# A change to a kernel

A Trainium2 kernel in raw Bass. Each change is traced through the code before it is run; then its result is given, and at the end why.

## The inputs

From the reference program:

~~~python
D_MODEL = 1024
BATCH = 1
SEQ = 512
DEPTH = 2
GRID_W = 64
CTX_LEN = 256
HEAD_DIM = 64
ROPE_BASE = 10000.0
EPS = 1e-6
NEG_INF = -1e30
ATTN_SCALE = HEAD_DIM ** -0.5
Q_BLOCK = 128
CHUNK = 128
A_GROUPS = 4
A_GROUP_DIM = 128
A_WIDTH = A_GROUPS * A_GROUP_DIM
B_HEADS = 4
B_QK_WIDTH = 2 * B_HEADS * HEAD_DIM
B_V_DIM = 2 * HEAD_DIM
B_V_WIDTH = B_HEADS * B_V_DIM
KV_START = 2 * A_WIDTH + B_QK_WIDTH
EVEN_IN = 2 * A_WIDTH + 2 * B_QK_WIDTH + B_V_WIDTH
EVEN_OUT = A_WIDTH + B_V_WIDTH
C_HEADS = 16
C_KV_HEADS = 4
C_GROUP = C_HEADS // C_KV_HEADS
WINDOW = 128
C_Q_WIDTH = C_HEADS * HEAD_DIM
C_KV_WIDTH = C_KV_HEADS * HEAD_DIM
C_IN = C_Q_WIDTH + 2 * C_KV_WIDTH
FFN_HIDDEN = ((8 * D_MODEL + 3 * 256 - 1) // (3 * 256)) * 256
N_EVEN = (DEPTH + 1) // 2
N_ODD = DEPTH // 2
N_MIXERS = 2
EXPAND = 2
D_INNER = EXPAND * D_MODEL
HG_HEAD_DIM = 128
HG_HEADS = D_INNER // HG_HEAD_DIM
HG_CHUNK = 32
N_HG_LAYERS = (DEPTH + 1) // 2
MLA_NOPE_DIM = 128
MLA_ROPE_DIM = 64
def setup_inputs(seed=0):
    out = dict(first_inputs(seed))
    for name, value in second_inputs(seed + 1).items():
        if name != "x":
            out[name + "_2"] = value
    return out
def setup_inputs(seed=0):
    import zlib
    import numpy as np
    out = dict(_drawn_inputs(seed))
    spreads = {}
    factors = {'norm1_g': 8.0,
     'norm2_g': 6.494,
     'sgu_b': 3.498,
     'diff_lq1': 200.0,
     'diff_lk1': 4.092,
     'diff_lq2': 4.177,
     'diff_subln_g': 8.0,
     'odd_sink': 8.0,
     'final_g': 2.7,
     'mla_qa_norm_2': 3.384,
     'ada_b_2': 3.043}
    for name, (base, spread) in spreads.items():
        noise = np.random.default_rng([zlib.crc32(name.encode()), seed]).standard_normal(out[name].shape)
        drawn = base * np.exp(spread * noise) if base else spread * noise
        out[name] = __import__('jax').numpy.asarray(drawn.astype(out[name].dtype))
    for name, factor in factors.items():
        out[name] = (out[name] * factor).astype(out[name].dtype)
    return out
~~~

## The kernel

This version passes the check below. Parts that the changes do not touch are left out, as marked.

~~~python
from contextlib import ExitStack
import math
import concourse.bass as bass
from concourse import mybir
F32 = mybir.dt.float32
F32R = mybir.dt.float32r
U8 = mybir.dt.uint8
BF16 = mybir.dt.bfloat16
ALU = mybir.AluOpType
ACT = mybir.ActivationFunctionType
AX_X = mybir.AxisListType.X
P = 128
D = 1024
DC = D // P
LAT, CTX = 512, 256
T = LAT + CTX
NT = T // P
QT = LAT // P
HID = 2816
HC = HID // P
EPS = 1e-6
HEAD = 64
SCALE = HEAD ** -0.5
LAM_INIT = 0.8 - 0.6 * math.exp(0.0)
HEADS = 16
MLA_SCALE = (128 + 64) ** -0.5
# ... lines 27 to 45 left out
PLAN_A = [("even_out", 2, 4), ("ffn_in0", 11, 4), ("ffn_out0", 2, 12),
          ("odd", 1, 12), ("odd_out", 2, 4), ("ffn_in1", 11, 4), ("ffn_out1", 2, 12),
          ("hg_out", 2, 8), ("mla_low", 1, 4), ("mla", 8, 4), ("mla_out", 2, 8)]
PLAN_B = [("even", 4, 5), ("hg", 16, 5)]
# ... lines 50 to 56 left out
    at, out = 0, {}
# ... lines 58 to 64 left out
COUNT = {name: (iters, per) for name, iters, per in PLAN_A + PLAN_B}
MOD = {}
for _l in range(2):
    for _i, _name in enumerate(("sh1", "sc1", "g1", "sh2", "sc2", "g2")):
        MOD[_name, _l] = 48 * _l + 8 * _i
    for _i, _name in enumerate(("sh", "sc", "gt")):
        MOD[_name, _l] = 96 + 24 * _l + 8 * _i
def build(nc, streamA, streamB, streamC, x_in, ctx2_in, smalls_in, consts_in, lvl_in, sgu_in, out):
    with ExitStack() as ctx:
# ... lines 74 to 76 left out
        def sem(name):
            if name not in sems:
                sems[name] = ctx.enter_context(nc.semaphore(name))
            return sems[name]
# ... lines 81 to 90 left out
        sq = sb("sq", [P, 2, T])
        rstd = sb("rstd", [P, T])
        consts = sb("consts", [P, N_CONST])
        smalls = sb("smalls", [P, N_SMALL])
        mod = sb("mod", [P, 144, 2])
        coef = sb("coef", [P, DC, 2])
# ... lines 97 to 102 left out
        gsq = sb("gsq", [P, DC, 2])
        FREE = 24832
        arena, arena_r = both("arena", [P, FREE])
        ps = ctx.enter_context(nc.psum_tensor("ps", [P, 8, 512], F32))
# ... lines 107 to 109 left out
        def SM(name):
            return smalls[:, SMALL[name][0]:SMALL[name][1]]
        ident, ones = C("ident"), C("ones")
# ... lines 113 to 163 left out
        E = dict(cat=tk(DC, T), u=tk(T), q=tk(T), k=tk(T), vT=tk(T), vvT=tk(T), vtok=tk(NT, P), vvtok=tk(NT, P),
# ... lines 165 to 186 left out
        H = dict(og=tk(HEADS // 2, T), S=tk(2, T), ql=tk(2, T), kl=tk(4, T))
        og_low_at = 16 * T
        H.update(vT=tk(T), A=rstd[:].rearrange("p (n c) -> p n c", c=P))
        HP = [dict(q=tk(T), z=tk(T), P=tk(2, T), k=tk(2, T), v=tk(NT, P)) for _ in range(2)]
# ... lines 191 to 217 left out
        SPLIT = [0, 1, 2, 3, 4, 5, 7]
# ... lines 219 to 226 left out
        FREE_AT, STATS_AT = {}, {}
# ... lines 228 to 237 left out
        def root_done(n):
            return n + 2 if n > 5 else n + 1
# ... lines 240 to 260 left out
        inv = st[:, 32:32 + NT]
        both_inv = st[:, 40:40 + 2 * QT]
        final_sq = sg[:, 0, 0:LAT]
# ... lines 264 to 266 left out
        def rstd_ps(t):
            return psf[:, 6 * 512 + t.start:6 * 512 + t.stop]
# ... lines 269 to 374 left out
        def _(pool):
# ... lines 376 to 415 left out
            pool.wait_ge(sem("hg_o"), HEADS)
# ... lines 417 to 419 left out
            pool.wait_ge(sem("ml_pl"), 8 * HEADS)
            split_A("mla_out")
        @block.tensor
        def _(pe):
# ... lines 424 to 449 left out
            def norm_stats(n):
                width = NORMS[n][4]
                cols = stat_cols(n)
                if n in SUMMED:
                    pe.wait_ge(sem("sq_added"), ADDED[n] + DC - 2)
# ... lines 455 to 463 left out
                    mm.then_inc(sem("stat_done"), 1)
                else:
                    for c in range(DC):
                        pe.wait_ge(sem("sq_ready"), SQ_AT[n] + c + 1)
                        for t in range(width // P):
                            mm = nc.tensor.matmul(cols[:, t:t + 1], sq[:, c % 2, t * P:(t + 1) * P], ones[:, 0:1],
                                                  start=c == 0 and t == 0, stop=c == DC - 1, skip_group_check=True)
                        mm.then_inc(sem("stat_done"), 1)
                pe.wait_ge(sem("rstd_ready"), root_done(n))
                for t in range(width // P):
                    mm = nc.tensor.transpose(rstd_ps(slice(t * P, (t + 1) * P)), inv[:, t:t + 1].broadcast_to([P, P]), ident)
                mm.then_inc(sem("rstd_spread"), 1)
            def context_stats():
                pe.wait_ge(sem("sq_added"), ADDED[4] + 1)
                for t in range(CTX // P):
                    at = LAT + t * P
                    mm = nc.tensor.matmul(ps[:, 5, 2 * QT + t:2 * QT + t + 1], rstd[:, at:at + P], ones[:, 0:1], start=t == 0,
                                          stop=True, skip_group_check=True)
                mm.then_inc(sem("stat_done"), 1)
            def context_spread():
                pe.wait_ge(sem("rstd_ready"), root_done(4))
                for t in range(CTX // P):
                    at = LAT + t * P
                    mm = nc.tensor.transpose(rstd_ps(slice(at, at + P)), inv[:, QT + t:QT + t + 1].broadcast_to([P, P]), ident)
                mm.then_inc(sem("rstd_spread"), 1)
            def both_sums():
                pe.wait_ge(sem("sq_added"), ADDED[5] + DC - 3)
                for i, total in enumerate((final_sq, rstd)):
                    for t in range(QT):
                        nc.tensor.matmul(ps[:, 5, 2 * t + i:2 * t + i + 1], total[:, t * P:(t + 1) * P], ones[:, 0:1],
                                         start=i == 0 and t == 0, stop=False, skip_group_check=True)
            def both_squares(c):
                pe.wait_ge(sem("sq_ready"), SQ_AT[5] + c + 1)
                for t in range(QT):
                    mm = nc.tensor.matmul(ps[:, 5, 2 * t:2 * t + 2], sq[:, c % 2, t * P:(t + 1) * P], gsq[:, c, :], start=False,
                                          stop=c == DC - 1, skip_group_check=True)
                if c == DC - 1:
                    mm.then_inc(sem("stat_done"), 1)
            def both_spread():
                pe.wait_ge(sem("rstd_ready"), root_done(5))
                for t in range(QT):
                    mm = nc.tensor.transpose(rstd_ps(slice(t * P, (t + 1) * P)), both_inv[:, t:t + 1].broadcast_to([P, P]), ident)
                mm.then_inc(sem("rstd_spread"), 1)
            def final_spread():
# ... lines 508 to 510 left out
                mm.then_inc(sem("rstd_spread"), 1)
# ... lines 512 to 527 left out
            def ada_fold(group, bank, col, buf=0):
# ... lines 529 to 532 left out
                mm.then_inc(sem("ada_sum"), 1)
            def out_product(name, width):
                nk, last_slot = OUT[name], COUNT[name][1] - 1
                for g in range(2):
# ... lines 537 to 562 left out
                                block(k, n)
                    for k in range(head, nk - tail):
# ... lines 565 to 574 stand in the diff
                                pe.wait_ge(sem("product_free"), product_free(name, 4 * g + n, 0))
                            block(k, n)
                    for n in range(4 if tail else 0):
                        for k in range(nk - tail, nk):
                            if n == 0:
                                ready(k)
                            if name == "ffn_out1" and n == 3 and k == nk - 1:
                                both_sums()
# ... lines 583 to 589 stand in the diff
                            continue
                        if s == 1:
# ... lines 592 to 599 left out
                        if s == 2 and width == T:
                            pe.wait_ge(sem("ada_copied"), g + 12 * (l + 1) + 1)
# ... lines 602 to 607 stand in the diff
                rows = [slice(half * HEAD, (half + 1) * HEAD) for half in range(2)]
                def group(g):
# ... lines 610 to 612 left out
                    def ahead(s, t0, tn, ks):
                        if t0 == 0 and ks[0] == 0:
                            pe.wait_ge(sem("splitB"), splitB_after(name, g + 1, s))
                        t = slice(t0, t0 + tn)
# ... lines 617 to 638 left out
                    def turn(u):
                        pe.wait_ge(sem("ev_p"), g * 6 + u + 1)
                        if u > 0:
                            pe.wait_ge(sem("ev_pt"), g * 6 + u)
                        for n in range(0 if u < QT else QT, NT):
                            mm = nc.tensor.transpose(psf[:, 4 * 512 + n * P:4 * 512 + (n + 1) * P],
                                                     E["p"][:, 2 * (u % 2), n * P:(n + 1) * P], ident)
                        mm.then_inc(sem("ev_tr2"), 1)
# ... lines 647 to 736 left out
            def odd():
# ... lines 738 to 741 left out
                def values_to_tokens(chunks, at):
                    for i, n in enumerate(chunks):
                        mm = nc.tensor.transpose(psf[:, at + i * P:at + (i + 1) * P], vT[:, n * P:(n + 1) * P], ident)
                    mm.then_inc(sem("od_vtr"), 1)
# ... lines 746 to 839 left out
                def turn(U, h):
                    w = window(U)[4]
                    pe.wait_ge(sem("od_p"), 2 * U + h + 1)
                    if U == 0 and h == 0:
                        pe.wait_ge(sem("od_cp"), od_copied("t0"))
                    else:
                        pe.wait_ge(sem("od_pt"), 2 * U + h)
                    if h == 0 and U:
                        pe.wait_ge(sem("od_out"), U)
                    for n in range((w + CTX) // P):
                        mm = nc.tensor.transpose(psf[:, 4 * 512 + n * P:4 * 512 + (n + 1) * P], O["p"][:, h, n * P:(n + 1) * P], ident)
                    mm.then_inc(sem("od_tr"), 1)
                def values(U):
                    hp, qt, lo, hi, w = window(U)
                    tokens = list(range(lo, hi)) + [QT, QT + 1]
                    pe.wait_ge(sem("od_pt"), 2 * U + 2)
                    if U == 16:
                        pe.wait_ge(sem("od_cp"), od_copied("t1"))
                    for n, c in enumerate(tokens):
                        for h in range(2):
                            mm = nc.tensor.matmul(ps[h * HEAD:(h + 1) * HEAD, 5, P:2 * P],
                                                  vtok[hp // QT][:, c, h * HEAD:(h + 1) * HEAD],
                                                  O["pT"][:, h, n * P:(n + 1) * P], start=n == 0, stop=n == len(tokens) - 1,
                                                  skip_group_check=True)
                    mm.then_inc(sem("od_pv"), 1)
# ... lines 865 to 874 left out
            def hgrn():
                def tile(h, s, bank, ks=range(DC)):
                    split_product_B("hg", h, s, bank, 5, ks)
                def values_to_tokens(h):
                    pe.wait_ge(sem("hg_vT"), h + 1)
                    for n in range(NT):
                        mm = nc.tensor.transpose(psf[:, 1024 + n * P:1024 + (n + 1) * P], H["vT"][:, n * P:(n + 1) * P], ident)
                    mm.then_inc(sem("hg_vtr"), 1)
# ... lines 883 to 893 left out
                def step(h, e, follow, ahead):
                    nxt = h + 1
# ... lines 896 to 904 left out
                    if follow:
                        tile(nxt, 1, 2, second)
# ... lines 907 to 909 left out
                    if follow:
                        pe.wait_ge(sem("hg_q"), nxt + 1)
# ... lines 912 to 919 stand in the diff
                        tile(nxt, 3, 2, first)
                    pairs(h, 4)
                    if follow:
                        tile(nxt, 3, 2, second)
                    pairs(h, 5)
                    if follow:
                        pe.wait_ge(sem("hg_gate"), nxt * 2 + 1)
                        tile(nxt, 4, 0, first)
# ... lines 928 to 942 left out
                    for d in range(2):
                        pe.wait_ge(sem("hg_kt"), h * 2 + d + 1)
                        if d == 0 and follow:
                            pe.wait_ge(sem("hg_gate"), nxt * 2 + 2)
# ... lines 947 to 959 left out
                    if follow:
                        pe.wait_ge(sem("hg_z"), nxt + 1)
# ... lines 962 to 976 left out
                context = slice(LAT, T)
# ... lines 978 to 987 left out
                for k in range(DC):
                    pe.wait_ge(sem("a_ready"), a_before(5) + k + 1)
                    for s in range(2):
                        mm = part(s, [k], 2 * s, slice(0, LAT))
# ... lines 992 to 995 left out
                pe.wait_ge(sem("rstd_ready"), KEPT)
                tile(0, 2, 4)
                values_to_tokens(0)
                tile(0, 3, 6)
                pe.wait_ge(sem("hg_q"), 1)
# ... lines 1001 to 1009 stand in the diff
            def mla():
# ... lines 1011 to 1014 left out
                for t in range(QT):
                    for k in range(2):
                        nc.tensor.matmul(ps[:, 0, t:t + 1], M["qsq"][:, k, t * P:(t + 1) * P], ones[:, 0:1], start=k == 0,
# ... lines 1018 to 1067 left out
                def scores(h, e, at):
                    B = MP[e]
# ... lines 1070 to 1090 left out
                def step(h, e, follow):
                    n = h + 1
                    def turn(u):
                        pe.wait_ge(sem("ml_p"), h * 4 + u + 1)
                        for half in range(2):
                            if u > 0:
                                pe.wait_ge(sem("ml_pl"), (h * 4 + u) * 2 + half - 1)
                            for c in range(3):
                                at = (3 * half + c) * P
                                mm = nc.tensor.transpose(turned(half)[:, c, :], M["p"][:, u % 2, at:at + P], ident)
                            mm.then_inc(sem("ml_tr"), 1)
# ... lines 1102 to 1169 left out
            nc.tensor.matmul(ps[:, 3, 0:2], ones, E["lam"][:, 0:2], start=True, stop=True).then_inc(sem("lam_sum"), 1)
# ... lines 1171 to 1196 left out
        def _(act):
            def ada_copy(group, bank=None, buf=0, folded=None):
                act.wait_ge(sem("readC"), (group + 1) * RC)
                if folded is not None:
                    act.wait_ge(sem("ada_sum"), folded)
                src = ps[:, 5, 256:512] if bank is None else ps[:, bank, 0:256]
                nc.scalar.activation(rows[:, buf, 0:256], src, ACT.Copy).then_inc(sem("ada_copied"), 1)
            def root_table():
                nc.scalar.activation(st[:, 63:64], ones[:, 0:1], ACT.Sqrt)
            def square(n, c, src):
                width = NORMS[n][4]
                if n in SUMMED:
                    dst = rstd[:, 0:width] if c == 0 else sq[:, c % 2, 0:width]
                    if c >= 3:
                        act.wait_ge(sem("sq_added"), ADDED[n] + c - 2)
                else:
# ... lines 1213 to 1218 stand in the diff
                    act.dma_start(x_dram[:, c - 3:c + 1, 0:SPILL[n]], x[:, c - 3:c + 1, 0:SPILL[n]]).then_inc(x_out[c // 4], 16)
            def residual_square(n, c):
# ... lines 1221 to 1232 left out
                    square(n, c, x[:, c, 0:width])
                    spill(n, c)
# ... lines 1235 to 1241 stand in the diff
                norm_root(n)
                norm_bias(n)
            def shifted(n, c):
                m = MODULATED.index(n)
                shift = MOD[NORMS[n][3], NORMS[n][1]]
                if n in SPILL and c % 4 == 0:
                    act.wait_ge(x_out[c // 4], 16 * (SPILLS.index(n) + 1))
                act.wait_ge(sem("scaled"), DC * m + c + 1)
                for t0, tn, v in spans(n):
                    t = slice(t0, t0 + tn)
                    last = nc.scalar.activation((x_r if n in SPLIT else a)[:, c, t], a[:, c, t], ACT.Identity,
                                                bias=mod[:, shift + c, v:v + 1])
                last.then_inc(sem("a_high" if n in SPLIT else "a_ready"), 1)
            def norm_bias(n):
                if n in MODULATED:
                    for c in range(DC):
                        shifted(n, c)
                        if n == 5 and c == 3:
                            act.wait_ge(sem("rstd_spread"), KEPT)
                            nc.scalar.activation(kept, ps[:, 5, :], ACT.Copy).then_inc(sem("rstd_ready"), 1)
# ... lines 1262 to 1267 left out
            def x_back(n):
                w = SPILL[n]
# ... lines 1270 to 1282 stand in the diff
            def out_high(name, p, src):
                g, k = divmod(p, OUT[name])
# ... lines 1285 to 1288 left out
            def even():
                def group(g):
# ... lines 1291 to 1340 left out
                    nc.scalar.activation(E["lstd"], E["lstd"], ACT.Sqrt).then_inc(sem("ev_vstd"), 1)
# ... lines 1342 to 1366 left out
            def odd():
# ... lines 1368 to 1372 left out
                def exps(U):
# ... lines 1374 to 1376 left out
                    for h in range(2):
# ... lines 1378 to 1380 left out
                        nc.scalar.activation(O["p"][:, h, 0:w + CTX], psf[:, at:at + w + CTX], ACT.Exp, bias=st[:, 8 + h:9 + h],
                                             scale=SCALE, accum_out=st[:, 16 + h:17 + h]).then_inc(sem("od_exp"), 1)
# ... lines 1383 to 1388 left out
                def late(U):
                    hp, u = divmod(U, QT)
                    if u == 0 and hp == 2:
                        act.wait_ge(sem("od_vtr"), 2)
                        nc.scalar.activation(vtok[1][:, LAT:T], ps[:, 7, 0:CTX], ACT.Copy).then_inc(sem("od_cp"), 1)
# ... lines 1394 to 1401 left out
                    elif u == 2 and hp == 0:
                        act.wait_ge(sem("od_ctx"), 1)
                        nc.scalar.activation(k[1][:, LAT:T], ps[:, 7, 0:CTX], ACT.Copy).then_inc(sem("od_cp"), 1)
                    elif u == 2 and hp == 1:
                        act.wait_ge(sem("od_ctx"), 2)
                        nc.scalar.activation(vT[:, LAT:T], ps[:, 7, 0:CTX], ACT.Copy).then_inc(sem("od_cp"), 1)
# ... lines 1408 to 1432 left out
                act.dma_start(x[:, :, LAT:T], ctx2_in).then_inc(sem("ctx2_in"), 16)
            def out_finished(name, c):
                if c % 4 < 3:
                    act.wait_ge(sem("out_done"), out_done(name, c))
                else:
                    act.wait_ge(readA, readA_after(name, c // 4, COUNT[name][1] - 1))
            def out_squares(name, src, ready, n):
# ... lines 1440 to 1442 left out
                for p in range(4 if name == "even_out" else 0, 2 * nk):
                    if ready % 2 == 0 and p == nk - 2:
                        act.wait_ge(sem("source_ready"), ready)
# ... lines 1446 to 1455 stand in the diff
                    residual_square(n, c)
                    if n == 5 and c in (5, 6):
# ... lines 1458 to 1482 left out
            def hgrn():
# ... lines 1484 to 1487 left out
                def gate(h, e, d, bank):
# ... lines 1489 to 1491 left out
                    nc.scalar.activation(HP[e]["k"][:, 1 - d, :], src, ACT.Sigmoid, scale=-1.0).then_inc(sem("hg_gate"), 1)
                def bounded(g, e, d):
# ... lines 1494 to 1496 left out
                    nc.scalar.activation(k_, k_, ACT.Copy, scale=oml[:, d, bass.ds(g, 1), e]).then_inc(sem("hg_k"), 1)
                def values(h, e):
                    act.wait_ge(sem("hg_vtr"), h + 1)
                    nc.scalar.activation(HP[e]["v"].rearrange("p a b -> p (a b)"), psf[:, 1024:1024 + T], ACT.Copy) \
                        .then_inc(sem("hg_v"), 1)
# ... lines 1502 to 1505 left out
                def step(g, e, follow, ahead):
                    h, G = g * 2 + e, g + e
                    nxt, B = h + 1, HP[1 - e]
                    if follow:
                        evacuate(nxt, 0, 0, B["q"], ACT.Silu, "hg_q")
# ... lines 1511 to 1518 stand in the diff
                            high(nxt + 1, 0)
                        bounded(G, 1 - e, 1)
                    for d in range(2):
                        act.wait_ge(sem("hg_ktr"), h * 2 + d + 1)
                        nc.scalar.activation(flat(ktok(d))[:, d * P:], psf[:, 3072 - 1024 * d + d * P:3072 - 1024 * d + T], ACT.Copy) \
                            .then_inc(sem("hg_kt"), 1)
                    if follow:
                        evacuate(nxt, 4, 0, B["z"], ACT.Silu, "hg_z")
                        if ahead:
                            high(nxt + 1, 1)
                            high(nxt + 1, 2)
                    act.wait_ge(sem("hg_o"), h + 1)
                    nc.scalar.activation(H["kl"][:, 0, :], psf[:, 3072:3072 + T], ACT.Square).then_inc(sem("hg_osq"), 1)
                    act.wait_ge(sem("hg_inv"), h + 1)
                    nc.scalar.activation(inv[:, 0:NT], inv[:, 0:NT], ACT.Sqrt)
                    act.drain()
                    for n in range(NT):
                        last = nc.scalar.activation(H["kl"][:, 1, n * P:(n + 1) * P], psf[:, 3072 + n * P:3072 + (n + 1) * P],
                                                    ACT.Copy, scale=inv[:, n:n + 1])
                    last.then_inc(sem("hg_on"), 1)
# ... lines 1539 to 1556 left out
            def mla():
# ... lines 1558 to 1564 left out
                nc.scalar.activation(M["root"], M["root"], ACT.Sqrt).then_inc(sem("ml_set_act"), 1)
# ... lines 1566 to 1589 left out
                def exps(h, u):
# ... lines 1591 to 1594 left out
                    nc.scalar.activation(M["p"][:, c, :], psf[:, 1024 * c:1024 * c + T], ACT.Exp, bias=st[:, 8 + c:9 + c],
                                         scale=MLA_SCALE, accum_out=st[:, 16 + c:17 + c]).then_inc(sem("ml_exp"), 1)
                def step(h, e, follow):
                    n = h + 1
                    def copy_p(u):
                        for half in range(2):
                            act.wait_ge(sem("ml_tr"), (h * 4 + u) * 2 + half + 1)
                            nc.scalar.activation(rounded(M["pT"][:, 3 * half:3 * half + 3, u * P:(u + 1) * P]), turned(half), ACT.Copy) \
                                .then_inc(sem("ml_pt"), 1)
                    if follow:
                        weights(n, 1 - e)
                        positional(n, 1 - e)
                    copy_p(0)
                    exps(h, 2)
                    if follow:
                        latent_queries(n, 1 - e)
                    exps(h, 3)
                    copy_p(1)
                    copy_p(2)
                    if follow:
                        rotated(n, 1 - e)
                    copy_p(3)
                    if follow:
                        gate(n, 1 - e)
                    act.wait_ge(sem("ml_oc_done"), h + 1)
                    nc.scalar.activation(M["oc"], ps[:, 6, :], ACT.Copy).then_inc(sem("ml_oc"), 1)
                    if follow:
                        exps(n, 0)
                        exps(n, 1)
# ... lines 1624 to 1674 left out
        def _(dve):
            TT, TS, STT = nc.vector.tensor_tensor, nc.vector.tensor_scalar, nc.vector.scalar_tensor_tensor
            def norm_low(n, c):
                shift = MOD[NORMS[n][3], NORMS[n][1]]
                dve.wait_ge(sem("a_high"), DC * SPLIT.index(n) + c + 1)
                for t0, tn, v in spans(n):
                    t = slice(t0, t0 + tn)
# ... lines 1682 to 1727 stand in the diff
                dve.wait_ge(sem("stat_done"), STATS_AT[n])
# ... lines 1729 to 1735 stand in the diff
                    nc.vector.reciprocal(both_inv, both_inv).then_inc(sem("inv_ready"), 1)
                else:
                    TS(inv[:, 0:nt], stat_cols(n), 1.0 / D, EPS, ALU.mult, ALU.add)
                    dve.drain()
                    nc.vector.reciprocal(inv[:, 0:nt], inv[:, 0:nt]).then_inc(sem("inv_ready"), 1)
                if n == 0:
                    dve.wait_ge(sem("ada_sum"), 4)
                    m, b = ada_places(0, 4, 4)
                    ada_mod(flat(m), flat(b), 2, 0)
# ... lines 1745 to 1751 left out
                dve.wait_ge(sem("rstd_spread"), root_done(n))
                dve.drain()
                def add_back(c):
                    dve.drain()
                    TT(x[:, c, 0:width], x[:, c, 0:width], a[:, c, 0:width], ALU.add).then_inc(sem("x_ready"), 1)
                for c in range(DC):
                    for t0, tn, v in pieces(width):
                        t = slice(t0, t0 + tn)
                        if scale:
                            last = STT(a[:, c, t], x[:, c, t], coef[:, c, v:v + 1], rstd_ps(t), ALU.mult, ALU.mult)
                        else:
                            STT(a[:, c, t], a[:, c, t], coef[:, c, v:v + 1], rstd_ps(t), ALU.mult, ALU.mult)
                    if scale:
                        last.then_inc(sem("scaled"), 1)
                    if n in SPLIT and c >= 1:
                        norm_low(n, c - 1)
                    if n in (6, 8) and c == 0:
                        dve.wait_ge(sem("x_back"), 16 * (6 if n == 6 else 7))
                    if not scale:
                        add_back(c)
                if n in SPLIT:
                    norm_low(n, DC - 1)
            def ada_mod(dst, bias, bank, col):
                TT(dst, ps[:, bank, col:col + dst.shape[1]], bias, ALU.add)
# ... lines 1776 to 1782 stand in the diff
                return m, b
            def out_low(name, p, src):
# ... lines 1785 to 1788 left out
            def residual(name, gate, width, back, n, src):
# ... lines 1790 to 1792 left out
                def add_to_x(c):
# ... lines 1794 to 1797 left out
                    else:
                        dve.wait_ge(readA, readA_after(name, c // 4, COUNT[name][1] - 1))
                    for t0, tn, v in pieces(width):
                        xs, at = x[:, c, t0:t0 + tn], 1024 * (c % 4) + t0
                        last = STT(xs, psf[:, at:at + tn], mod[:, gate + c, v:v + 1], xs, ALU.mult, ALU.add)
# ... lines 1803 to 1810 stand in the diff
                    if 5 <= p - nk < 8:
                        add_square(n, p - nk - 4)
# ... lines 1813 to 1821 left out
            def final_scale(c):
                if c == 0:
                    dve.wait_ge(sem("rstd_ready"), KEPT)
# ... lines 1825 to 1836 left out
            def add_square(n, c):
                width = NORMS[n][4]
# ... lines 1839 to 1853 stand in the diff
                        TT(one(hidden_g[:, :, :, 0:width], g, j), sg[:, j, 0:width],
                           psf[:, (4 * j + 2) * 512:(4 * j + 2) * 512 + width], ALU.mult)
                        if j == 1:
                            dve.wait_ge(sem("ada_sum"), g + 12 * (l + 1) + 1)
# ... lines 1858 to 1863 stand in the diff
                TT(dst, dst, cos, ALU.mult)
            def even():
# ... lines 1866 to 1868 left out
                mod_p, bias_p = ada_places(2, 4)
                def group(g):
                    follow = g < 3
                    vps = psf[:, 3072:3072 + T].rearrange("p (n c) -> p n c", c=P)
                    def maxima(u):
# ... lines 1874 to 1879 left out
                        TS(st[:, 8 + c:10 + c], st[:, c:c + 2], -SCALE, None, ALU.mult).then_inc(sem("ev_mx"), 1)
                    def difference(u):
# ... lines 1882 to 1891 left out
                        STT(p0[:, LAT:T], p1[:, 0:CTX], st[:, 25 + c:26 + c], p0[:, LAT:T], ALU.mult, ALU.add).then_inc(sem("ev_p"), 1)
                    def rope_in(i, dst, bank):
# ... lines 1894 to 1897 left out
                        TT(dst[:, 0:LAT], dst[:, 0:LAT], E["tmp"][:, i, :], ALU.add).then_inc(sem("ev_rope"), 1)
# ... lines 1899 to 1918 left out
                    nc.vector.reciprocal(E["lstd"], E["lstd"]).then_inc(sem("ev_vinv"), 1)
# ... lines 1920 to 1922 left out
                    for n in range(NT):
                        last = TS(E["vtok"][:, n, :], vps[:, n, :], E["mv"][:, n, 0:1], E["lstd"][:, n:n + 1],
                                  ALU.subtract, ALU.mult)
                    last.then_inc(sem("ev_vn"), 1)
# ... lines 1927 to 1939 left out
                    dve.wait_ge(sem("ada_sum"), g * 2 + 6)
# ... lines 1941 to 1960 left out
            def odd():
                for i, name in enumerate(("ident", "maskl", "maskr")):
                    last = nc.vector.tensor_copy(band[:, i, :], C(name))
# ... lines 1964 to 2006 left out
            def hgrn():
# ... lines 2008 to 2049 left out
                def step(g, e, store, follow, ahead=True):
                    hd, B = g * 2 + e, HP[e]
                    nxt = hd + 1
# ... lines 2053 to 2073 left out
                    for i in range(5):
                        for d in range(2):
# ... lines 2076 to 2078 left out
                            add = added(d, n)
# ... lines 2080 to 2122 left out
            def mla():
# ... lines 2124 to 2170 left out
                def step(g, e, follow):
                    h = g * 2 + e
                    n = h + 1
                    def normalise(u):
                        c = u % 2
                        dve.wait_ge(sem("ml_exp"), h * 4 + u + 1)
                        nc.vector.reciprocal(st[:, 24 + c:25 + c], st[:, 16 + c:17 + c])
                        dve.drain()
                        TS(M["p"][:, c, :], M["p"][:, c, :], st[:, 24 + c:25 + c], None, ALU.mult).then_inc(sem("ml_p"), 1)
                    def low(u):
                        at = slice(u * P, (u + 1) * P)
                        for half in range(2):
                            n = slice(3 * half, 3 * half + 3)
                            dve.wait_ge(sem("ml_pt"), (h * 4 + u) * 2 + half + 1)
                            TT(ML["pT"][:, n, at], turned(half), plain(rounded(M["pT"][:, n, at])), ALU.subtract) \
                                .then_inc(sem("ml_pl"), 1)
                    normalise(0)
                    if follow:
                        weights_low(n, 1 - e)
                    normalise(1)
                    maxima(h, 2)
                    maxima(h, 3)
                    low(0)
                    normalise(2)
                    if follow:
                        queries_low(n, 1 - e)
                    normalise(3)
                    low(1)
                    if follow:
                        rope_q(n, 1 - e)
                    low(2)
                    if follow:
                        positional_low(n, 1 - e)
                    low(3)
                    if follow:
                        maxima(n, 0)
                        maxima(n, 1)
                    dve.wait_ge(sem("ml_o"), h + 1)
                    TT(one(og_g, g, e), ps[:, 6, :], MP[e]["z"], ALU.mult).then_inc(sem("ml_free"), 1)
# ... lines 2210 to 2271 left out
def make_consts(np):
# ... lines 2273 to 2291 left out
    inv = np.float32(10000.0) ** (-np.arange(16, dtype=np.float32) / np.float32(16))
# ... lines 2293 to 2372 left out
        for at in (0, HEAD):
# ... lines 2374 to 2394 left out
    for name, src in (("norm1_g", "norm1_g"), ("norm2_g", "norm2_g"), ("norm_pre", "norm_pre_2"), ("norm_post", "norm_post_2")):
# ... lines 2396 to 2420 left out
~~~

## The check

Each version is built for the chip and then run in the instruction-level simulator with its race detector on. The run must end, and the outputs must be finite and agree with the reference within bounds. A version can fail by a data race, a semaphore race, a deadlock, NaN or inf, wrong values, a read of memory that it has not written, or a refusal by the build. The simulator fills memory that was never written with NaN and refuses most reads of bytes that still belong to an earlier tile.

## Change 1, to the kernel above

~~~diff
--- before.py
+++ after.py
@@ -565,10 +565,6 @@
                         if name == "ffn_out1" and g == 0:
                             if k == 2:
                                 ada_fold(35, 7, 256)
-                            if k == 14:
-                                context_stats()
-                            if k == 18:
-                                context_spread()
                         ready(k)
                         for n in range(4):
                             if k == 0:
@@ -583,7 +579,7 @@
                             block(k, n)
             def ffn_in(l, width):
                 name = f"ffn_in{l}"
-                with pe.Fori(0, COUNT[name][0]) as g:
+                def turn(g):
                     for s in range(RA):
                         pe.wait_ge(sem("ffn_up_free" if s % 2 else "ffn_gate_free"), g * 2 + (24 * l + s // 2 + 1))
                         if s == 0:
@@ -602,6 +598,16 @@
                         if s == RA - 1:
                             ada_fold(g + 12 * (l + 1), 7, 256)
                         split_product_A(name, g, s, 2 * s, width, 1 + 2 * l)
+                if l == 0:
+                    with pe.Fori(0, COUNT[name][0]) as g:
+                        turn(g)
+                else:
+                    for g in range(COUNT[name][0]):
+                        turn(g)
+                        if g == 2:
+                            context_stats()
+                        if g == 5:
+                            context_spread()
             def even():
                 name = "even"
                 first, second, whole = range(DC // 2), range(DC // 2, DC), range(DC)
@@ -912,8 +918,8 @@
                         tile(nxt, 2, 0, first)
                     pairs(h, 2)
                     if follow:
+                        values_to_tokens(nxt)
                         tile(nxt, 2, 0, second)
-                        values_to_tokens(nxt)
                     pairs(h, 3)
                     if follow:
                         pe.wait_ge(sem("hg_v"), nxt + 1)
@@ -1001,9 +1007,8 @@
                 tile(0, 4, 0)
                 pe.wait_ge(sem("hg_z"), 1)
                 tile(1, 0, 0)
-                with pe.Fori(0, HEADS // 2 - 1) as g:
-                    for e in range(2):
-                        step(g * 2 + e, e, True, True)
+                for h in range(HEADS - 2):
+                    step(h, h % 2, True, True)
                 step(HEADS - 2, 0, True, False)
                 step(HEADS - 1, 1, False, False)
                 pe.wait_ge(sem("source_ready"), 5)
@@ -1213,6 +1218,8 @@
                     dst = sq[:, c % 2, 0:width]
                     if c >= 2:
                         act.wait_ge(sem("stat_done"), STATS_AT[n] - DC + c - 1)
+                if n == 5 and c == 0:
+                    nc.scalar.activation(final_sq, src, ACT.Square, scale=SM("final_g")[:, 0:1])
                 nc.scalar.activation(dst, src, ACT.Square).then_inc(sem("sq_ready"), 1)
             def spill(n, c):
                 if n in SPILL and c % 4 == 3:
@@ -1235,7 +1242,7 @@
             def norm_root(n):
                 act.wait_ge(sem("inv_ready"), n + 1)
                 r = inv[:, QT:NT] if n == 4 else both_inv if n == 5 else inv[:, 0:NORMS[n][4] // P]
-                nc.scalar.activation(r, r, ACT.Sqrt).then_inc(sem("rstd_ready"), 1)
+                nc.scalar.activation(r, r, ACT.Sqrt, scale=float(D) if n == 5 else 1.0).then_inc(sem("rstd_ready"), 1)
             def norm(n):
                 if n not in FROM_PRODUCT:
                     norm_squares(n)
@@ -1270,13 +1277,24 @@
                 act.dma_start(x[:, :, 0:w], x_dram[:, :, 0:w]).then_inc(sem("x_back"), 16)
             def ffn_in(l, width):
                 name = f"ffn_in{l}"
-                with act.Fori(0, COUNT[name][0]) as g:
+                def turn(g):
                     ada_copy(g + 12 * (l + 1), folded=g + 12 * (l + 1))
                     for j in range(2):
                         act.wait_ge(readA, readA_after(name, g, 2 * j))
                         act.wait_ge(sem("ffn_up_free"), g * 2 + (24 * l + j + 1))
                         nc.scalar.activation(sg[:, j, 0:width], psf[:, 4 * j * 512:4 * j * 512 + width], ACT.Silu) \
                             .then_inc(sem("ffn_gate_free"), 1)
+                if l == 0:
+                    with act.Fori(0, COUNT[name][0]) as g:
+                        turn(g)
+                else:
+                    for g in range(COUNT[name][0]):
+                        turn(g)
+                        if g == 3:
+                            norm_root(4)
+                        if g == 6:
+                            for c in range(DC):
+                                shifted(4, c)
                 act.wait_ge(readA, readA_after(name, COUNT[name][0] - 1, RA - 1))
                 x_back(1 + 2 * l)
                 ada_copy(12 * (l + 1) + COUNT[name][0], folded=12 * (l + 1) + COUNT[name][0])
@@ -1446,10 +1464,6 @@
                     out_high(name, p, src)
                     if p == 4:
                         root_table()
-                    if n == 5 and p == 16:
-                        norm_root(4)
-                    if n == 5 and 21 <= p < 21 + 2 * DC and p % 2:
-                        shifted(4, (p - 21) // 2)
                     if 3 <= p - nk < 7:
                         residual_square(n, p - nk - 3)
                 for c in range(4, DC):
@@ -1511,8 +1525,8 @@
                         high(nxt, 3)
                         evacuate(nxt, 1, 2, H["vT"], ACT.Copy, "hg_vT")
                         high(nxt, 4)
+                        values(nxt, 1 - e)
                         gate(nxt, 1 - e, 0, 0)
-                        values(nxt, 1 - e)
                         bounded(G, 1 - e, 0)
                         gate(nxt, 1 - e, 1, 2)
                         if ahead:
@@ -1682,46 +1696,35 @@
                     last = STT(a_r[:, c, t], a[:, c, t], mod[:, shift + c, v:v + 1], x_r[:, c, t].bitcast(F32),
                                ALU.add, ALU.subtract)
                 last.then_inc(sem("a_ready"), 1)
-            def context(p):
+            def context_squares():
                 t = slice(LAT, T)
-                if p == 0:
-                    nc.vector.memset(gsq[:], 1.0)
+                nc.vector.memset(gsq[:], 1.0)
+                dve.drain()
+                TT(gsq[:, :, 0], SM("final_g"), SM("final_g"), ALU.mult)
+                dve.wait_ge(sem("ctx2_in"), 16)
+                TT(rstd[:, t], x[:, 0, t], x[:, 0, t], ALU.mult)
+                for c in range(1, DC):
+                    TT(sq[:, 0, t], x[:, c, t], x[:, c, t], ALU.mult)
                     dve.drain()
-                    STT(gsq[:, :, 0], SM("final_g"), 1.0 / D, SM("final_g"), ALU.mult, ALU.mult)
-                    dve.wait_ge(sem("ctx2_in"), 16)
-                if 2 <= p < 2 + DC:
-                    c = p - 2
+                    last = TT(rstd[:, t], rstd[:, t], sq[:, 0, t], ALU.add)
                     dve.drain()
-                    if c == 0:
-                        TT(rstd[:, t], x[:, c, t], x[:, c, t], ALU.mult)
-                    else:
-                        TT(sq[:, 0, t], x[:, c, t], x[:, c, t], ALU.mult)
-                        dve.drain()
-                        last = TT(rstd[:, t], rstd[:, t], sq[:, 0, t], ALU.add)
-                        if c == DC - 1:
-                            last.then_inc(sem("sq_added"), 1)
-                if p == 11:
-                    dve.wait_ge(sem("ada_sum"), 36)
-                    m, b = ada_places(35, 1, 4)
-                    ada_mod(m[:, 0, :], b[:, 0, :], 7, 256)
-                if p == 15:
-                    dve.wait_ge(sem("stat_done"), STATS_AT[4])
-                    TS(inv[:, QT:NT], ps[:, 5, 2 * QT:2 * QT + CTX // P], 1.0 / D, EPS, ALU.mult, ALU.add)
-                    dve.drain()
-                    nc.vector.reciprocal(inv[:, QT:NT], inv[:, QT:NT]).then_inc(sem("inv_ready"), 1)
-                    gain = SM("norm_pre")[:, 0:16].rearrange("p (c v) -> p c v", v=2)
-                    m = MOD["sc", 0]
-                    STT(coef[:], mod[:, m:m + DC, :], 1.0, gain, ALU.add, ALU.mult)
-                    dve.drain()
-                    TT(coef[:, :, 0], coef[:, :, 0], SM("final_g"), ALU.mult)
-                if p == 19:
-                    dve.wait_ge(sem("rstd_spread"), root_done(4))
-                if 20 <= p <= 20 + 2 * DC and p % 2 == 0:
-                    c = (p - 20) // 2
-                    if c < DC:
-                        STT(a[:, c, t], x[:, c, t], coef[:, c, 1:2], rstd_ps(t), ALU.mult, ALU.mult).then_inc(sem("scaled"), 1)
-                    if c > 0:
-                        norm_low(4, c - 1)
+                last.then_inc(sem("sq_added"), 1)
+            def context_inverse():
+                dve.wait_ge(sem("stat_done"), STATS_AT[4])
+                TS(inv[:, QT:NT], ps[:, 5, 2 * QT:2 * QT + CTX // P], 1.0 / D, EPS, ALU.mult, ALU.add)
+                dve.drain()
+                nc.vector.reciprocal(inv[:, QT:NT], inv[:, QT:NT]).then_inc(sem("inv_ready"), 1)
+                gain = SM("norm_pre")[:, 0:16].rearrange("p (c v) -> p c v", v=2)
+                m = MOD["sc", 0]
+                STT(coef[:], mod[:, m:m + DC, :], 1.0, gain, ALU.add, ALU.mult)
+                dve.drain()
+                TT(coef[:, :, 0], coef[:, :, 0], SM("final_g"), ALU.mult)
+            def context_scaled():
+                t = slice(LAT, T)
+                dve.wait_ge(sem("rstd_spread"), root_done(4))
+                dve.drain()
+                for c in range(DC):
+                    STT(a[:, c, t], x[:, c, t], coef[:, c, 1:2], rstd_ps(t), ALU.mult, ALU.mult).then_inc(sem("scaled"), 1)
             def norm(n):
                 gains, l, scale, shift, width = NORMS[n]
                 gain = SM(gains)[:, 16 * l:16 * l + 16].rearrange("p (c v) -> p c v", v=2) if scale or shift else None
@@ -1729,7 +1732,7 @@
                 nt = width // P
                 if n == 5:
                     stats = ps[:, 5, 0:2 * QT].rearrange("p (t i) -> p t i", i=2)
-                    TS(both_inv[:, QT:2 * QT], stats[:, :, 1], 1.0 / D, EPS, ALU.mult, ALU.add)
+                    TS(both_inv[:, QT:2 * QT], stats[:, :, 1], EPS * D, None, ALU.add)
                     dve.drain()
                     STT(both_inv[:, 0:QT], both_inv[:, QT:2 * QT], EPS, stats[:, :, 0], ALU.mult, ALU.add)
                     dve.drain()
@@ -1776,7 +1779,7 @@
             def ada_last(l):
                 dve.wait_ge(sem("ada_sum"), 12 * (l + 2))
                 m, b = ada_places(12 * (l + 1) + 11, 1, 4)
-                ada_mod(m[:, 0, :], b[:, 0, :], 4, 0)
+                ada_mod(m[:, 0, :], b[:, 0, :], 7 if l else 4, 256 if l else 0)
             def ada_places(first, n, c=8):
                 m = mod[:, c * first:c * (first + n), :].rearrange("p (g c) v -> p g (c v)", c=c)
                 b = SM("ada_b")[:, 2 * c * first:2 * c * (first + n)].rearrange("p (g c) -> p g c", c=2 * c)
@@ -1803,8 +1806,8 @@
                     last.then_inc(sem("product_free"), 1)
                 for p in range(4 if name == "even_out" else 0, 2 * nk):
                     out_low(name, p, src)
-                    if n == 5:
-                        context(p)
+                    if n == 5 and p == 11:
+                        ada_last(1)
                     if p == nk + 1:
                         for c in range(4):
                             add_to_x(c)
@@ -1839,15 +1842,12 @@
                 dve.wait_ge(sem("sq_ready"), SQ_AT[n] + c + 1)
                 dve.drain()
                 if n == 5:
-                    if c == 1:
-                        TS(final_sq, rstd[:, 0:LAT], gsq[:, 0, 0:1], None, ALU.mult)
-                        dve.drain()
                     STT(final_sq, sq[:, c % 2, 0:LAT], gsq[:, c, 0:1], final_sq, ALU.mult, ALU.add)
                 TT(rstd[:, 0:width], rstd[:, 0:width], sq[:, c % 2, 0:width], ALU.add).then_inc(sem("sq_added"), 1)
             def ffn_in(l, width):
                 name = f"ffn_in{l}"
                 m, b = ada_places(12 * (l + 1), 11, 4)
-                with dve.Fori(0, COUNT[name][0]) as g:
+                def turn(g):
                     for j in range(2):
                         dve.wait_ge(readA, readA_after(name, g, 2 * j + 1))
                         dve.wait_ge(sem("ffn_gate_free"), g * 2 + (24 * l + j + 3))
@@ -1858,6 +1858,20 @@
                             ada_mod(flat(m[:, bass.ds(g, 1), :]), flat(b[:, bass.ds(g, 1), :]), 7, 256)
                         dve.drain()
                         dve.sem_inc(sem("ffn_up_free"), 1)
+                if l == 0:
+                    with dve.Fori(0, COUNT[name][0]) as g:
+                        turn(g)
+                else:
+                    context_squares()
+                    for g in range(COUNT[name][0]):
+                        turn(g)
+                        if g == 3:
+                            context_inverse()
+                        if g == 6:
+                            context_scaled()
+                        if g == 7:
+                            for c in range(DC):
+                                norm_low(4, c)
                 dve.sem_inc(sem("source_ready"), 1)
             def rope(dst, rotated, tmp, cos, sin):
                 TT(tmp, rotated, sin, ALU.mult)
~~~

### Trace

1. Hunks in order.
 - PE `out_product`: `context_stats()` and `context_spread()` leave k == 14 and k == 18 of ffn_out1; `ada_fold(35, 7, 256)` stays.
 - PE `ffn_in`: body becomes `turn(g)`. For l == 1 it is unrolled, with `context_stats()` (bank 5, `sq_added`, `stat_done`) after turn 2 and `context_spread()` (bank 7, `rstd_ready`, `rstd_spread`) after turn 5.
 - PE hgrn: `values_to_tokens(nxt)` moves before the second half of tile 2; the Fori is unrolled.
 - ACT `square`: for n == 5, c == 0 writes `final_sq`. `norm_root`: scale D for n == 5.
 - ACT `ffn_in`: unrolled for l == 1, with `norm_root(4)` after turn 3 and `shifted(4, c)` after turn 6. `out_squares` loses both.
 - ACT hgrn: `values` moves before `gate` d = 0.
 - DVE: `context(p)` becomes `context_squares`, `context_inverse`, `context_scaled`. Norm 5 constants change; `ada_last(1)` now makes the bank 7 col 256 read at p == 11; the `final_sq` seed is gone from `add_square`; `ffn_in` is unrolled for l == 1 with the pieces before turn 0 and after turns 3, 6 and 7.

2. Does the norm 5 arithmetic stay the same? Before: q = S/D + EPS, v = EPS·q + Sg/D. Now the second half holds S + EPS·D = D·q, and the first EPS·D·q + Sg = D·v, because `gsq[:, :, 0]` is now plain g² without 1/D. Reciprocal and `Sqrt` with `scale=float(D)` give sqrt(D/(D·v)) = 1/sqrt(v), and likewise for q. The values agree.

3. Is `final_sq` written before DVE's first read? ACT writes `Square` with per-partition scale g, which is g²x², and the next ACT instruction raises `sq_ready`. `add_square` for c = 1 waits `SQ_AT[n] + 2`, and ACT is strict FIFO, as the Trainium skill's PSUM page states. The buffer is `sg[:, 0, 0:LAT]`, whose last readers are the ffn_in1 multiplies on DVE; ACT reaches c = 0 only after products made from their result. That closes.

4. hgrn order. PE `values_to_tokens(nxt)` writes psf 1024..1791, banks 2 and 3, after `hg_vT >= nxt + 1`, which ACT raises on evacuating bank 2. ACT `values` then waits `hg_vtr >= nxt + 1`, no longer after the bank 0 gate. PE needs nothing from `gate` before it, and tile 3 into bank 2 still follows `pe.wait_ge(sem("hg_v"), nxt + 1)`. No cycle. The unrolled heads 0..13 pass plain integers, as the two tail calls do.

5. Do the new waits in ffn_in1 form a cycle? DVE `context_squares` waits `ctx2_in` 16, from a DMA at the end of an earlier ACT function, then raises `sq_added` before turn 0. PE takes it after turn 2. DVE after turn 3 waits `stat_done`. ACT after turn 3 waits `inv_ready` 5. PE after turn 5 waits `rstd_ready`, `root_done(4)` = 5. DVE after turn 6 waits `rstd_spread`, ACT after turn 6 waits `scaled`, DVE after turn 7 waits `a_high`. Each wait looks at an earlier turn, or the same turn of an engine that does not wait back. No deadlock.

6. Bytes of the context columns. `a[:, c, LAT:T]`, `x[:, c, LAT:T]`, `rstd[:, LAT:T]` and `sq[:, 0, LAT:T]` lie outside width LAT, which ffn_in1 uses, and `x_back(3)` comes after the loop. `shifted(4, c)` overwrites x only after `scaled`, so DVE's read is over.

7. Bank 7 after turn 6: can `ada_fold` of turn 7 meet DVE's eight `rstd_ps` reads? `ffn_up_free` for g = 7, s = 3 is 14 + 24 + 2 = 40, reached at the end of DVE turn 6, before `context_scaled`, so it does not order them. But ACT's `ada_copy(31)` stands behind `shifted(4, 0..7)`, which wait for all eight `scaled`. If the fold waits for that copy (its lines 529 to 532 are left out), the read comes first. The fold multiplies the copied rows, so such a wait is expected.

8. Bank 7 after turn 5: can `context_spread` meet DVE's `ada_mod(..., 7, 256)` of turn 5?
 - PE, turn 5, s = 3: `ada_fold(29, 7, 256)`, then `split_product_A(name, 5, 3, 6, ...)` into bank 6, then `context_spread()`.
 - Its only wait is `rstd_ready >= 5`, raised by ACT after turn 3, hence already met or met without regard to DVE turn 5.
 - It writes `rstd_ps(slice(at, at + P))` with at = 512 and 640: psf 3584..3839, which is bank 7, columns 0..255, all 128 partitions.
 - DVE, turn 5, j = 1: waits `readA_after(name, 5, 3)`, which the s = 3 product's end allows, multiplies from bank 6, waits `ada_sum >= 5 + 24 + 1 = 30`, then `ada_mod` reads `ps[:, 7, 256:...]`.
 - The read's completion reaches PE only through `ffn_up_free`, raised after it. That value is 26 + 10 + 2 = 38, and PE first waits for it in turn 6 (12 + 24 + 2 = 38), after the spread.
 So nothing orders the transposes against the read.

9. Are disjoint columns a defence? The Trainium skill's PSUM page says that two engines on one bank and quadrant at once collide, disjoint columns included. The kernel's own rule agrees: `if s == 2 and width == T:` waits `ada_copied` before writing bank 5, though the gate takes columns 0..255 and the ACT copy reads 256..511. Previously the spread at k == 18 waited for `rstd_ready`, which followed DVE's p == 15 and therefore its bank 7 read at p == 11. The move drops that order.

10. Bank 5, briefly. DVE `context_inverse` reads `ps[:, 5, 8:10]` after its turn 3. PE may already be in turn 4, since s = 1 needs 8 + 24 + 1 = 33, raised after DVE turn 3, j = 0. ACT copies bank 5 columns 256..511 once per turn, so PE writes that bank each turn; the exact place is left out. A second overlap is possible there, but it does not carry the verdict.

11. Remaining: `ada_last(1)` waits `ada_sum` 36 and reads bank 7 col 256, where group 35 is folded, with no spread near it now. `bass.ds(g, 1)` with an integer appears already in the tail calls of hgrn.

12. Weighing. Arithmetic, semaphore counts and the deadlock question come out clean. The unordered pair in bank 7 at turn 5, PE transpose against DVE read, stands on printed lines and exists on every run as a missing order. The bank 5 read is a second candidate. The forecast is a PSUM bank race reported by the detector; the remaining doubt is whether it compares by bank or by bytes, since the bytes themselves are disjoint.

Verdict before the run: it fails with a data race (chance of passing: 24 in 100).

### Result

The version failed with a data race.

~~~text
PsumBankConflict: PSUM bank conflict (core 0): PE WRITE(ps) and the earlier DVE READ(ps) both use PSUM bank 5, partitions 0-31, and nothing orders them: the earlier instruction is DVE instruction #1037 and engine PE is only synchronized with DVE instructions through #1036.
Prior Instruction I-22030 : DVE TensorScalarPtr wait:S[stat_done]>=5 out=[dt.float32@st_set+36:[[64, 128], [1, 2]]] in=[dt.float32@ps_set+2568:[[4096, 128], [1, 2]], 0.0009765625, 0.000001] op0=AluOpType.mult reverse0=False op1=AluOpType.add reverse1=False apply_transpose=False is_tensor_scalar_addr=False is_scalar_tensor_tensor=False is_tensor_tensor_scan=False negate_second_output=False 
Current Instruction I-7344 :  PE Matmult wait:S[landedC3]>=432 out=[dt.float32@ps_set+2816:[[4096, 32], [1, 256]]] in=[dt.float32@arena_set+19712:[[24832, 128], [1, 256]], dt.float32@spad_set+256:[[512, 128], [1, 32]]] start_tensor_calc=True stop_tensor_calc=False tile_size=(128, 32) tile_position=(0, 0) 
~~~

## Trying a fix

Step 10's bank 5 overlap: `ps_set+2568` with `stat_done>=5` is DVE `context_inverse`, columns 8 and 9; `ps_set+2816` is PE's write at column 256. PE must wait for `inv_ready` 5 before its next bank 5 write. Step 8's spread needs its own order in bank 7.

~~~diff
--- before.py
+++ after.py
@@ -597,5 +597,10 @@
                             pe.wait_ge(sem("ada_copied"), g + 12 * (l + 1) + 1)
                         if s == RA - 1:
+                            if l == 1 and g == 6:
+                                context_spread()
                             ada_fold(g + 12 * (l + 1), 7, 256)
+                            if l == 1 and g == 2:
+                                context_stats()
+                                pe.wait_ge(sem("inv_ready"), 5)
                         split_product_A(name, g, s, 2 * s, width, 1 + 2 * l)
                 if l == 0:
@@ -605,8 +610,4 @@
                     for g in range(COUNT[name][0]):
                         turn(g)
-                        if g == 2:
-                            context_stats()
-                        if g == 5:
-                            context_spread()
             def even():
                 name = "even"
@@ -1715,4 +1716,5 @@
                 dve.drain()
                 nc.vector.reciprocal(inv[:, QT:NT], inv[:, QT:NT]).then_inc(sem("inv_ready"), 1)
+            def context_coef():
                 gain = SM("norm_pre")[:, 0:16].rearrange("p (c v) -> p c v", v=2)
                 m = MOD["sc", 0]
@@ -1866,6 +1868,8 @@
                     for g in range(COUNT[name][0]):
                         turn(g)
+                        if g == 1:
+                            context_inverse()
                         if g == 3:
-                            context_inverse()
+                            context_coef()
                         if g == 6:
                             context_scaled()
~~~

DVE reads the statistics before turn 2, and PE waits for that read. `coef` stays after turn 3, since its scales are groups 26 and 27. The spread follows `ffn_up_free` 38 and precedes the fold whose `ada_sum` releases DVE, so bank 7 is ordered. PE reaches the statistics without DVE's turn 2, so no cycle shows. The left-out waits of `ada_fold` and the place of the bank 5 product remain the risk. Chance of passing: 77 in 100.

The patched version passed the check.

The run confirms that the check passes with `context_inverse()` before turn 2 and PE waiting for `inv_ready` 5; the patched version was not run on a chip. That order cures the bank 5 fault. "PE must wait for `inv_ready` 5" is too strong: any signal that the completion of the read feeds would do. DVE now waits for the sums before turn 2, an overlap given up. The read after turn 2 is another candidate. The spread's move was not tested alone; `ada_fold`'s waits were a guess.

## Why change 1 failed

The deciding rule is the PSUM page's in the Trainium skill: two engines on one bank and quadrant must be ordered, disjoint columns included. In the earlier passing kernel this read stood at p == 15 of ffn_out1, after the fold of group 35, the last of 144/4 = 36, and PE awaited `rstd_ready` at k == 18. By the page, overlap on a chip raises `PSUM_COLLISION` and mostly corrupts the read.

The trace in hindsight. Partly right cause: step 8, on the bank 7 spread against `ada_mod`, decided the forecast, while the reported pair is the one in step 10, left as "a second overlap is possible there, but it does not carry the verdict". The overlap was rightly seen, but the second half of that sentence is wrong: bank 5 is the conflict reported. Step 10's numbers hold: columns 8:10, and 8 + 24 + 1 = 33.

The result settles step 12's doubt: the detector compares by bank. Step 8's counts hold (26 + 10 + 2 = 38 and 12 + 24 + 2 = 38), but no run reported its pair. The patched version orders it, with the spread after the wait for `ffn_up_free` 38 and before the fold of turn 6.

Step 7 rested on the left-out wait in `ada_fold`, step 10 on the left-out place of the ada product.

To carry over. When a PSUM access moves to a place where another engine reads or writes the same bank and quadrant, look for an order between each such pair of accesses, even if the columns are disjoint: the later access must wait for something that the completion of the earlier one feeds.
